# A change to a kernel

A Trainium2 kernel in raw Bass. Each change is traced through the code before it is run; then its result is given, and at the end why.

## The inputs

From the reference program:

~~~python
D_MODEL = 1024
BATCH = 1
SEQ = 512
DEPTH = 4
DEC_BATCH = 8
DEC_SEQ = 4
PAST_LEN = 256
PAGE_SIZE = 128
N_MIXERS = 3
N_HG_LAYERS = (DEPTH + 2) // 3
N_AT_LAYERS = (DEPTH + 1) // 3
N_RW_LAYERS = DEPTH // 3
HG_HEADS = 8
HG_DK = 128
HG_DV = D_MODEL // HG_HEADS
HG_FDIM = HG_HEADS * HG_DK
HG_CHUNK = 64
HG_F_MIN = 1e-30
AT_HEADS = 8
AT_HD = D_MODEL // AT_HEADS // 2
AT_QBLK = 128
SUBLN_EPS = 1e-5
RW_HEAD = 64
RW_HEADS = D_MODEL // RW_HEAD
RW_DECAY_LORA = 64
RW_AAA_LORA = 64
RW_GATE_LORA = 128
RW_GN_EPS = 64e-5
D_FF = 256 * ((8 * D_MODEL + 3 * 256 - 1) // (3 * 256))
RMS_EPS = 1e-6
kernel_name = 'hybrid_hgrn2_diffattn_rwkv7_decode_step'
~~~

The reference program's inputs, by name, type and shape:

~~~text
x_prompt: float32 [1, 512, 1024]
x_sample: float32 [8, 4, 1024]
cache_k: float32 [1, 20, 128, 8, 128]
cache_v: float32 [1, 20, 128, 8, 128]
page_table: int32 [8, 2]
state_hgrn: float32 [2, 8, 8, 128, 128]
state_rwkv: float32 [1, 8, 16, 64, 64]
state_shift: float32 [1, 8, 1024]
norm_mix: float32 [4, 1024]
norm_ffn: float32 [4, 1024]
final_norm: float32 [1024]
ffn_w_in: float32 [4, 1024, 5632]
ffn_w_out: float32 [4, 2816, 1024]
hg_w_in: float32 [2, 1024, 4096]
hg_lb_raw: float32 [4, 1024]
hg_norm: float32 [2, 1024]
hg_w_out: float32 [2, 1024, 1024]
at_w_in: float32 [1, 1024, 3072]
at_lam: float32 [1, 4, 64]
at_subln: float32 [1, 128]
at_w_out: float32 [1, 1024, 1024]
rw_mix: float32 [1, 6, 1024]
rw_w_rkv: float32 [1, 3, 1024, 1024]
rw_w0: float32 [1, 1024]
rw_w1: float32 [1, 1024, 64]
rw_w2: float32 [1, 64, 1024]
rw_a0: float32 [1, 1024]
rw_a1: float32 [1, 1024, 64]
rw_a2: float32 [1, 64, 1024]
rw_g1: float32 [1, 1024, 128]
rw_g2: float32 [1, 128, 1024]
rw_k_k: float32 [1, 1024]
rw_k_a: float32 [1, 1024]
rw_r_k: float32 [1, 16, 64]
rw_ln_w: float32 [1, 1024]
rw_ln_b: float32 [1, 1024]
rw_w_o: float32 [1, 1024, 1024]
~~~

## The kernel

This version passes the check below. Parts that the changes do not touch are left out, as marked.

~~~python
import math
from contextlib import ExitStack
import numpy as np
import concourse.bass as bass
from concourse import mybir
F32 = mybir.dt.float32
I32 = mybir.dt.int32
F32R = mybir.dt.float32r
ALU = mybir.AluOpType
ACT = mybir.ActivationFunctionType
AX = mybir.AxisListType
D = 1024
P = 128
# ... lines 14 to 18 left out
HALF = NT // 2
# ... lines 20 to 35 left out
HD = 64
C2 = 64
N2 = NP_TOK // C2
# ... lines 39 to 47 left out
CONSTS = [("ident", P), ("ones", P), ("blocks", P), ("slopes", HEADS), ("bmask", NB), ("bmask2", NB),
          ("reset", NT), ("strict", C2), ("incl", C2), ("dist", NP_TOK), ("lvl64", 6 * 2 * C2), ("low", C2), ("eye64", C2), ("masks32", 5 * NS_TOK), ("stack", NS_TOK)]
# ... lines 50 to 61 left out
def constants():
# ... lines 63 to 68 left out
    put("ident", np.eye(P))
    put("ones", np.ones((P, P)))
    put("blocks", (i[:, None] // HD == i[None] // HD))
# ... lines 72 to 80 left out
    r[:NP_TOK:C2] = 0
    r[NP_TOK::TB] = 0
    put("reset", np.tile(r, (P, 1)))
    s, u = np.arange(P)[:, None] % C2, np.arange(C2)[None]
# ... lines 85 to 92 left out
        both = np.where(key < PAST, past, np.where(own, -(tt - new % TB).astype(np.float64), NEG))
# ... lines 94 to 101 left out
    lv = np.zeros((P, 6, 2, C2))
# ... lines 103 to 137 left out
        self.tensor, self.size, self.at = tensor, size, 0
# ... lines 139 to 144 left out
    base, at = {}, 0
# ... lines 146 to 153 left out
def build(nc, T, depth=DEPTH):
    UB = unit_bases(depth)
    with ExitStack() as ctx:
        def sb(name, shape, dt=F32):
            return ctx.enter_context(nc.sbuf_tensor(name, shape, dt))
        S = Semaphores(nc, ctx)
# ... lines 160 to 179 left out
        PS = ctx.enter_context(nc.psum_tensor("ps", [P, 8, 512], F32))
# ... lines 181 to 184 left out
        def const(name, rows=P):
# ... lines 186 to 189 left out
        def acc(k):
            return PS[:, 2 * k:2 * k + 2, 0:HALF]
# ... lines 192 to 204 left out
        ar.at = shared
# ... lines 206 to 256 left out
        rw_R, rw_K, rw_V = (ar.take(KC * NT) for _ in range(3))
        rw_hwa, rw_hg = ar.take(NT), ar.take(NT)
        rw_sh = ar.take(KC * 9)
        rw_ls, rw_lg = ([ar.take(P) for _ in range(2)] for _ in range(2))
        rw_lw = rw_R[:, 4 * NT:4 * NT + KC * 256]
        MW = N2 * C2
        rw_p, rw_bc, rw_kn, rw_pp, rw_rn, rw_k2, rw_be, rw_pi = (
# ... lines 264 to 267 left out
        rw_x, rw_xt, rw_zkt, rw_rbt, rw_rkt, rw_vtm, rw_ztm, rw_kptm, rw_bptm = (ar.take(MW) for _ in range(9))
# ... lines 269 to 287 left out
        rw_sq = [ar.take(NT)] * (HEADS - 1) + [rw_rn[0]]
# ... lines 289 to 295 left out
        TM = ("v", "z", "kp", "bp", "tms")
        SMP_MM = ("y", "xy", "hw", "u", "ut")
        SMP_EV = ("y", "hw", "u", "ut")
        NPAIR = N2 // 2
        SMP_AT = NPAIR * C2
        def two_banks(bank, half):
            return PS[:, bank:bank + 2, half * NPAIR * C2:(half + 1) * NPAIR * C2].rearrange("p b (n c) -> p b n c", c=C2)
        def in_order(ap):
            return ap.rearrange("p (n b c) -> p b n c", b=2, c=C2)
        def by_head(ap):
            return ap.rearrange("p (n b c) -> p b n c", b=2, c=C2)
        def block_of(hd, cp):
            return slice(cp * P + hd * C2, cp * P + (hd + 1) * C2)
        def upto(steps, step, h):
            return h * len(steps) + steps.index(step) + 1
        rw_heads = (slice(0, HD), slice(HD, P))
        rw_rows = (slice(0, NS_TOK), slice(HD, HD + NS_TOK))
        rw_under = (slice(NS_TOK, HD), slice(HD + NS_TOK, P))
        def of_pair(area, h, t0=0, t1=NT):
            return area[:, h * NT + t0:h * NT + t1]
# ... lines 316 to 340 left out
        def _(sp):
# ... lines 342 to 353 left out
            def units(src, width, ubase, off, count, first=False):
                def load(i, k, free):
# ... lines 356 to 358 left out
                    sp.dma_start(ring[:, u % 4 * SLOT:u % 4 * SLOT + width],
                                 src[bass.ds(i * 4 + (off + k), 1), :, :].rearrange("a p n -> (a p) n"))\
# ... lines 361 to 369 left out
            def attention_units(layer):
                src, base = T[f"w_mix{layer}"], UB[layer, "mix"]
                def load(h, n, row):
                    u = base + n
                    sp.wait_ge(S("unit_done"), h * 4 + (u - 3))
                    sp.dma_start(ring[:, u % 4 * SLOT:u % 4 * SLOT + D], src[bass.ds(row, 1), :, :].rearrange("a p n -> (a p) n"))\
# ... lines 376 to 405 left out
                for m in range(KC):
# ... lines 407 to 409 left out
                    sp.dma_start(ring[:, at:at + (HEADS - 1) * P].rearrange("p (h n) -> p h n", n=P),
                                 src[6:4 * HEADS - 1:4, :, ms].rearrange("h p n -> p h n")).then_inc(S(f"slot_in{u % 4}"), 16)
                    sp.dma_start(ring[:, at + (HEADS - 1) * P:at + HEADS * P], src[4 * HEADS - 1, :, ms])\
                      .then_inc(S(f"last_in{u % 4}"), 16)
            def rwkv_units(layer):
                src, base = T[f"w_mix{layer}"], UB[layer, "mix"]
                for n in range(3 * HEADS):
# ... lines 417 to 419 left out
                    sp.dma_start(ring[:, u % 4 * SLOT:u % 4 * SLOT + D], src[row, :, :]).then_inc(S(f"slot_in{u % 4}"), 16)
                for m in range(KC):
# ... lines 422 to 426 left out
                    sp.dma_start(ring[:, at:at + (HEADS - 1) * P].rearrange("p (h n) -> p h n", n=P),
                                 src[6:4 * HEADS - 1:4, :, ms].rearrange("h p n -> p h n")).then_inc(S(f"slot_in{u % 4}"), 16)
                    sp.dma_start(ring[:, at + (HEADS - 1) * P:at + HEADS * P], src[4 * HEADS - 1, :, ms])\
# ... lines 430 to 450 left out
        def _(pe):
            def unit(k, a, rhs, blocks=KC, start=True, stop=True):
                for c in range(blocks):
                    for hf in range(2):
                        mm = pe.matmul(PS[:, 2 * a + hf, 0:HALF], slot(k, c), rhs(c, hf),
                                       start=start and c == 0, stop=stop and c == blocks - 1)
                return mm
            def from_h(c, hf):
                return h3[:, c, hf * HALF:(hf + 1) * HALF]
            def loaded(k, i, ubase):
                pe.wait_ge(S(f"slot_in{k}"), i * 16 + 16 * (ubase // 4 + 1))
            def norm(name, a):
                pe.wait_ge(S("norm_acc"), sums(name) + KC - 1)
                for hf in range(2):
                    mm = pe.matmul(PS[:, 2 * a + hf, 0:HALF], const("ones"), nm_acc[:, hf * HALF:(hf + 1) * HALF],
                                   start=True, stop=True)
                mm.then_inc(S("norm_ssq"), 1)
            def norm_part(squares, a, first):
                for hf in range(2):
                    mm = pe.matmul(PS[:, 2 * a + hf, 0:HALF], const("ones"), squares[:, hf * HALF:(hf + 1) * HALF],
                                   start=first, stop=not first, skip_group_check=True)
                return mm
            def folded(name):
                for last in range(2):
# ... lines 475 to 478 left out
                    src = nm_sq[(KC - 1) % 2] if last else nm_acc
                    for q in range(4):
                        mm = pe.matmul(PS[q * 32:(q + 1) * 32, 0, 0:NT // 4], const("ones")[:, 0:32],
                                       src[:, q * (NT // 4):(q + 1) * (NT // 4)], start=not last, stop=bool(last), skip_group_check=True)
# ... lines 483 to 488 left out
            def block_product(a, w, c, hi, lo, start, stop):
                ws = slice(c * P, (c + 1) * P)
                for n, (part, rhs) in enumerate(((wh3[w], hi), (wh3[w], lo), (wl3[w], hi))):
                    for hf in range(2):
                        o = c * NT + hf * HALF
                        mm = pe.matmul(PS[:, 2 * a + hf, 0:HALF], part[:, ws], rhs[:, o:o + HALF],
                                       start=start and n == 0, stop=stop and n == 2)
                return mm
            def feed_forward(layer):
                name = norm_name(layer, "f")
                x_sem, x0 = x_ready(layer, "m")
                def product(a, w, hi, lo, blocks, ready=None, count=0):
                    for c in range(blocks):
                        if ready:
                            pe.wait_ge(S(ready), count + c + 1)
                        mm = block_product(a, w, c, hi, lo, c == 0, c == blocks - 1)
# ... lines 505 to 534 left out
            def hgrn(layer):
# ... lines 536 to 549 left out
                def level_products(n, bank, c, keys, queries):
                    if n < SMALL:
                        for ts in hg_blocks:
                            mm = pe.matmul(PS[ts, bank, c * TILE:(c + 1) * TILE], keys[:, ts], queries[:, ts], start=True, stop=True)
                        return mm
                    w = 1 << (n - 1)
                    for t in range(0, P, 2 * w):
                        mm = pe.matmul(PS[t:t + w, bank, c * w:(c + 1) * w], keys[:, t:t + w], queries[:, t + w:t + 2 * w],
                                       start=True, stop=True)
                    return mm
                def value_turn(h, bank):
                    for c in range(NCH):
                        pe.transpose(PS[:, bank, c * P:(c + 1) * P], hg_v[:, c * P:(c + 1) * P], const("ident"))
                    pe.transpose(PS[0:2 * NS_TOK, bank + 1, 0:P], hg_v[:, NP_TOK:NT + NS_TOK], const("ident")).then_inc(S(L + "vt_mm"), 1)
                def mix(h, more, hand=False):
# ... lines 565 to 596 left out
                    for c in range(NCH):
                        pe.transpose(PS[:, 6, c * P:(c + 1) * P], hg_ks[:, c * P:(c + 1) * P], const("ident"))
                    pe.transpose(PS[0:2 * NS_TOK, 7, 0:P], hg_ks[:, NP_TOK:NT + NS_TOK], const("ident")).then_inc(S(L + "kt_mm"), 1)
# ... lines 600 to 621 left out
                    for b in range(NB):
                        rows = slice(b % 4 * NS_TOK, (b % 4 + 1) * NS_TOK)
                        pe.matmul(PS[rows, 5, P:2 * P], hg_qx[:, b * NS_TOK:(b + 1) * NS_TOK], hg_s0[:, b * P:(b + 1) * P],
                                  start=b < 4, stop=b > 4, skip_group_check=True)
                    pe.matmul(PS[0:NS_TOK, 5, P:2 * P], hg_ats[0:NS_TOK, :], hg_vts[0:NS_TOK, :], start=False, stop=True,
                              skip_group_check=True).then_inc(S(L + "smp_mm"), 1)
# ... lines 628 to 681 left out
            def out_rows(L, h, base, rhs, d, accs):
                for m in range(KC):
# ... lines 684 to 687 left out
                    for hf in range(2):
                        mm = pe.matmul(PS[:, 2 * accs[m % len(accs)] + hf, 0:HALF], slot((base + d) % 4, m),
                                       rhs[:, hf * HALF:(hf + 1) * HALF], start=True, stop=True)
                    mm.then_inc(S(L + "out_mm") if m < KC - 1 else S("unit_done"), 1)
            def attention(layer):
                ident = const("ident")
# ... lines 694 to 734 left out
                def mix(h, more):
# ... lines 736 to 755 left out
                    def turn(n):
# ... lines 757 to 761 left out
                        for kb in range(NCH - n):
                            ks = slice(kb * P, (kb + 1) * P)
                            mm = pe.transpose(PS[:, 6, ks], at_p[n % 2][0][:, ks], ident)
# ... lines 765 to 787 left out
                    for c in range(NCH):
                        pe.transpose(PS[:, 0, c * P:(c + 1) * P], at_v[:, c * P:(c + 1) * P], ident)
                    pe.transpose(PS[0:NS_TOK, 1, 0:P], at_v[:, NP_TOK:NT], ident).then_inc(S("at_vt_mm"), 1)
# ... lines 791 to 827 left out
                    for half in range(2):
                        hs = slice(half * P, (half + 1) * P)
                        pe.matmul(PS[:, 6, hs], at_atn[0:NS_TOK, hs], at_vts[0:NS_TOK, :], start=True, stop=False,
                                  skip_group_check=True)
                        for pg in range(PAGES):
                            for g in range(4):
                                o, k0 = (half * PAGES + pg) * 16 + g * TB, ((4 * half + g) * PAGES + pg) * P
                                mm = pe.matmul(PS[NS_TOK * g:NS_TOK * g + TB, 6, hs], at_att[:, o:o + TB], at_vc[:, k0:k0 + P],
                                               start=False, stop=pg == PAGES - 1, skip_group_check=True)
# ... lines 837 to 839 left out
                    for c in range(NCH):
                        pe.transpose(PS[:, 7, c * P:(c + 1) * P], at_os[:, c * P:(c + 1) * P], ident)
                    for half in range(2):
                        mm = pe.transpose(PS[:, 6, (2 + half) * P:(3 + half) * P],
                                          at_os[:, NP_TOK + half * P:NP_TOK + (half + 1) * P], ident)
# ... lines 845 to 852 left out
                out_block(1, KC - 1)
                for m in range(2, KC):
                    for c in range(KC):
                        out_block(m, c)
            def rwkv(layer):
                base = UB[layer, "mix"]
                ident, blocks = const("ident"), const("blocks")
                folded(norm_name(layer, "m"))
                def unit_block(n, c):
                    k, h = n // HEADS, n % HEADS
                    if c == 0:
                        pe.wait_ge(S("rw_wl"), n + 1)
                        if n >= 2:
                            pe.wait_ge(S("rw_ev"), n - 1)
                    if h == 0 or n == 1:
                        pe.wait_ge(S("rw_hl"), KC * k + c + 1)
                    mm = block_product(n % 2, n % 2, c, hh, hl, c == 0, c == KC - 1)
                    if c == KC - 1:
                        mm.then_inc(S("unit_done"), 1)
                    elif h == HEADS - 1 and k < 2:
                        mm.then_inc(S("rw_free"), 1)
                def unit_all(n):
                    for c in range(KC):
                        unit_block(n, c)
                def over_tokens(a, w, src):
# ... lines 878 to 883 stand in the diff
                            cs = slice((2 * cp + par) * C2, (2 * cp + par + 1) * C2)
                            mm = pe.matmul(PS[rw_heads[par], bank + hd, (NPAIR * half + cp) * C2:(NPAIR * half + cp + 1) * C2],
                                           a[rw_heads[hd], cs], b[rw_heads[hd], cs], start=True, stop=True, skip_group_check=True)
                    return mm
                def by_token(*products):
                    for cp in range(NPAIR):
                        for hd in range(2):
                            at = block_of(hd, cp)
                            for bank, a, b, turned in products:
                                for par in range(2):
                                    rows = rw_heads[par]
                                    mm = pe.matmul(PS[rw_heads[1 - par if turned else par], bank, at], a[rows, at], b[rows, at],
                                                   start=True, stop=True, skip_group_check=True)
                    return mm
                def to_feature(bank, half, a, b, first=False, last=False):
                    for cp in range(NPAIR):
                        for par, hd in ((0, 0), (1, 1), (1, 0), (0, 1)):
                            rows, at = rw_heads[par], block_of(hd, cp)
                            mm = pe.matmul(PS[rw_heads[hd], bank + par, (NPAIR * half + cp) * C2:(NPAIR * half + cp + 1) * C2],
                                           a[rows, at], b[rows, at], start=first and cp == 0, stop=last, skip_group_check=True)
                    return mm
                def hidden_wa():
                    pe.wait_ge(S("rw_xm"), KC + 2)
                    pe.wait_ge(S("rw_lw_in"), 16)
                    for c in range(KC):
                        for hf in range(2):
                            o = c * NT + hf * HALF
                            pe.matmul(PS[0:HD, 4 + hf, 0:HALF], rw_lw[:, c * 256:c * 256 + HD], rw_K[:, o:o + HALF],
                                      start=c == 0, stop=c == KC - 1)
                            mm = pe.matmul(PS[HD:P, 4 + hf, 0:HALF], rw_lw[:, c * 256 + HD:c * 256 + P], rw_V[:, o:o + HALF],
                                           start=c == 0, stop=c == KC - 1)
                    mm.then_inc(S("rw_lora_mm"), 1)
                def hidden_g():
                    pe.wait_ge(S("rw_xm"), KC + 3)
                    for c in range(KC):
                        for hf in range(2):
                            o = c * NT + hf * HALF
                            mm = pe.matmul(PS[:, 6 + hf, 0:HALF], rw_lw[:, c * 256 + P:(c + 1) * 256], rw_K[:, o:o + HALF],
                                           start=c == 0, stop=c == KC - 1)
                    mm.then_inc(S("rw_lora_mm"), 1)
                def key_norm(n, a):
# ... lines 925 to 946 stand in the diff
                        pe.wait_ge(S("rw_prep"), upto(PREP, "ops", n))
                        pe.wait_ge(S("rw_prep_ev"), upto(PREP_EV, "a", n))
                        if n >= 2:
                            pe.wait_ge(S("rw_gn_ev"), upto(GN_EV, "rt", n - 2))
                    if k == 2:
                        pe.wait_ge(S("rw_prep"), upto(PREP, "bonus", n))
                    if k == 4:
                        pe.wait_ge(S("rw_masked"), upto(MASKED, "x", n))
                    pairs = ((rw_be[s], rw_pp[s]), (rw_pp[s], rw_be[s]), (rw_k2[s], rw_pp[s]),
                             (rw_be[s], of_pair(rw_R, n)), (rw_k2[s], of_pair(rw_R, n)))
                    if k < 5:
                        by_feature(k % 4 // 2 * 2, k % 2, *pairs[k]).then_inc(S("rw_mat_mm"), 1)
                        return
                    for m, (a, b) in enumerate(pairs):
                        for hd, rows, under in zip(rw_heads, rw_rows, rw_under):
                            at, out = (4, under) if m == 3 else (m, rows)
                            mm = pe.matmul(PS[out, 1, SMP_AT + at * NS_TOK:SMP_AT + (at + 1) * NS_TOK], a[hd, NP_TOK:NT], b[hd, NP_TOK:NT],
                                           start=True, stop=True)
                    mm.then_inc(S("rw_mat_mm"), 1)
                def turn(h, k):
                    s = h % 2
                    src = (of_pair(rw_V, h), rw_pp[s], rw_bc[s], rw_kn[s])
                    if k == 0:
                        pe.wait_ge(S("rw_masked"), upto(MASKED, "rbt", h))
                    if k >= 2:
# ... lines 972 to 981 stand in the diff
                                at, out = (2, under) if m == 3 else (m, rows)
                                mm = pe.matmul(PS[out, bank, at * HD:(at + 1) * HD], src[m][hd, NP_TOK:NT], ident[hd, hd],
                                               start=True, stop=True)
                    mm.then_inc(S("rw_tm_mm"), 1)
                def sample_inverse(h):
                    s = h % 2
                    pe.wait_ge(S("rw_s_inv"), 2 * h + 1)
                    if h:
                        pe.wait_ge(S("rw_state"), h)
                    for rows in rw_rows:
                        mm = pe.matmul(PS[rows, 5, 0:NS_TOK], rw_mls[s][rows, :], rw_xs[s][rows, :], start=True, stop=True)
                    mm.then_inc(S("rw_smp_mm"), 1)
                def sample_inverse_2(h):
                    s = h % 2
                    pe.wait_ge(S("rw_smp_ev"), upto(SMP_EV, "y", h))
                    for rows in rw_rows:
                        mm = pe.matmul(PS[rows, 5, NS_TOK:2 * NS_TOK], rw_ys[s][rows, :], rw_xts[s][rows, :], start=True, stop=True)
                    mm.then_inc(S("rw_smp_mm"), 1)
                def sample_hw(h):
                    s = h % 2
                    pe.wait_ge(S("rw_tm_ev"), upto(TM, "tms", h))
                    pe.wait_ge(S("rw_s_inv"), 2 * h + 2)
                    for rows, hd in zip(rw_rows, rw_heads):
                        pe.matmul(PS[rows, 5, 128:128 + HD], rw_ms[s][rows, 2 * NS_TOK:3 * NS_TOK], rw_tms[s][rows, 0:HD],
                                  start=True, stop=True)
                    for rows, hd in zip(rw_rows, rw_heads):
                        mm = pe.matmul(PS[hd, 5, 192:192 + NS_TOK], rw_tms[s][rows, HD:2 * HD], rw_xts[s][rows, :],
                                       start=True, stop=True)
                    mm.then_inc(S("rw_smp_mm"), 1)
                def sample_u(h, part):
                    s = h % 2
                    if part == 0:
                        pe.wait_ge(S(f"rw_s0_in{s}"), 16 * (h // 2 + 1))
                        for rows, hd in zip(rw_rows, rw_heads):
                            pe.matmul(both_sides(PS[hd, 7, 0:2 * NS_TOK], 0), rw_hvs[s][rows, :], by_sample(rw_xts[s][rows, :]), start=True, stop=False,
                                      skip_group_check=True)
                    for b in range(part * NB // 2, (part + 1) * NB // 2):
                        bs = slice(b * 2 * TB, (b + 1) * 2 * TB)
                        for hd in rw_heads:
                            mm = pe.matmul(PS[hd, 7, bs], rw_st0[s][hd, b * HD:(b + 1) * HD], rw_wr[s][hd, bs],
                                           start=False, stop=True, skip_group_check=True)
                    if part == 1:
                        mm.then_inc(S("rw_smp_mm"), 1)
                def sample_turn(h):
                    s = h % 2
                    pe.wait_ge(S("rw_smp_ev"), upto(SMP_EV, "u", h))
                    for under, hd in zip(rw_under, rw_heads):
                        mm = pe.matmul(PS[under, 7, 64:64 + HD], rw_ufm[s][hd, :], ident[hd, hd], start=False, stop=True, skip_group_check=True)
                    mm.then_inc(S("rw_smp_mm"), 1)
                def sample_out(h):
                    s = h % 2
                    pe.wait_ge(S("rw_smp_ev"), upto(SMP_EV, "ut", h))
                    for hd in rw_heads:
                        mm = pe.matmul(both_sides(PS[hd, 7, 0:2 * NS_TOK], 1), rw_tms[s][hd, 0:HD], by_sample(rw_ms[s][hd, 4 * NS_TOK:5 * NS_TOK]),
                                       start=False, stop=True, skip_group_check=True)
                    mm.then_inc(S("rw_o_mm"), 1)
                def sample_state(h):
                    s = h % 2
                    pe.wait_ge(S("rw_vx"), h + 1)
                    pe.wait_ge(S("rw_st"), N2 * (h + 1))
                    pe.wait_ge(S("rw_op_ev"), h + 1)
                    for hd in rw_heads:
                        mm = pe.matmul(PS[hd, 5, :], rw_tms[s][hd, 2 * HD:3 * HD], rw_vx[s][hd, :], start=True, stop=True)
                    mm.then_inc(S("rw_dss_mm"), 1)
                def mean(g):
# ... lines 1047 to 1057 stand in the diff
                    pe.wait_ge(S(f"rw_lg_in{g % 2}"), 16 * (g // 2 + 1))
                    over_tokens(0, rw_lg[g % 2], rw_hg).then_inc(S("rw_g_mm"), 1)
                def pair(h):
                    s, n, g = h % 2, h + 1, h - 1
                    more, former = n < HEADS, g >= 0
                    r = of_pair(rw_R, h)
                    def level(lv, *more_products):
                        if lv == 1:
                            pe.wait_ge(S("rw_x0"), h + 1)
                            if h:
                                pe.wait_ge(S("rw_op_ev"), h)
                        else:
                            pe.wait_ge(S("rw_x_ev"), (INV - 1) * h + lv - 1)
                        x = rw_z[0] if lv == 1 else rw_x
                        return by_token((4, rw_mt[s], x, lv > 1), *more_products)
                    def level_2(lv):
                        pe.wait_ge(S("rw_y_ev"), INV * h + lv)
                        if lv > 1:
                            pe.wait_ge(S("rw_xt_ev"), INV * h + lv - 1)
                        elif h:
                            pe.wait_ge(S("rw_o_ev"), h)
                        z, xt = rw_z[lv], rw_z0t if lv == 1 else rw_xt
                        turned = lv == 1 or lv == INV
                        products = [(7, z, xt, turned)]
                        if lv < INV:
# ... lines 1083 to 1110 left out
                    level(5, (6, rw_zkt, rw_vtm, False)).then_inc(S("rw_y_mm"), 1)
# ... lines 1112 to 1115 left out
                    to_feature(4, 0, rw_kptm, rw_vtm, first=True)
                    to_feature(4, 1, rw_vtm, rw_rkt)
                    pe.wait_ge(S("rw_xt_ev"), INV * h + INV)
                    by_token((6, rw_xt, rw_hv[s], False)).then_inc(S("rw_post_mm"), 1)
                    by_token((7, rw_xt, rw_ztm, False)).then_inc(S("rw_post_mm"), 1)
                    pe.wait_ge(S("rw_post_ev"), 2 * h + 1)
                    to_feature(4, 0, rw_bptm, rw_nu)
                    to_feature(4, 1, rw_nu, rw_rbt).then_inc(S("rw_s_mm"), 1)
                    pe.wait_ge(S("rw_post_ev"), 2 * h + 2)
                    to_feature(6, 0, rw_w[s], rw_bptm, first=True, last=True)
# ... lines 1126 to 1130 left out
                    def prompt_out(c):
                        for hd in rw_heads:
                            mm = pe.matmul(PS[hd, 4 + c % 2, (NPAIR + c // 2) * C2:(NPAIR + c // 2 + 1) * C2], rw_st[s][hd, (c - 1) * HD:c * HD],
                                           r[hd, c * C2:(c + 1) * C2], start=False, stop=True, skip_group_check=True)
                        return mm
                    for c in range(1, N2):
                        cs, st = slice(c * C2, (c + 1) * C2), rw_st[s][:, (c - 1) * HD:c * HD]
# ... lines 1138 to 1140 left out
                        bank, at = 4 + c % 2, c // 2 * C2
                        for hd in rw_heads:
                            mm = pe.matmul(PS[hd, bank, at:at + C2], rw_at[s][hd, cs], st[hd, :], start=False, stop=True, skip_group_check=True)
# ... lines 1144 to 1215 left out
        def _(act):
            def square(name, src, c):
                if c > 2:
                    act.wait_ge(S("norm_acc"), sums(name) + c - 2)
                act.activation(nm_sq[c % 2] if c else nm_acc, src[:, c, :], ACT.Square).then_inc(S("norm_sq"), 1)
# ... lines 1221 to 1228 left out
            def high(L, gain, src, dst, c):
                act.activation(dst[:, c * NT:(c + 1) * NT], src[:, c, :], ACT.Copy, scale=vec3[:, gain, c:c + 1])\
# ... lines 1231 to 1303 left out
            def hgrn(layer):
# ... lines 1305 to 1323 left out
                def value_turned(h, bank):
                    act.wait_ge(S(L + "vt_mm"), h + 1)
                    act.activation(hg_vt, PS[:, bank, :], ACT.Copy)
                    act.activation(hg_vts[0:2 * NS_TOK, :], PS[0:2 * NS_TOK, bank + 1, 0:P], ACT.Copy).then_inc(S(L + "vt_ev"), 1)
# ... lines 1328 to 1378 left out
            def attention(layer):
# ... lines 1380 to 1391 left out
                def mix(h, more):
# ... lines 1393 to 1405 left out
                    def square_sum(n, bank, at):
                        act.activation(at_sq, PS[:, bank, at * P:(at + 1) * P], ACT.Square, accum_out=c_ssq[:, n:n + 1])
# ... lines 1408 to 1471 left out
            def rwkv(layer):
# ... lines 1473 to 1475 left out
                def high_part(src, c):
                    act.activation(hh[:, c * NT:(c + 1) * NT], of_pair(src, c), ACT.Copy).then_inc(S("rw_hh"), 1)
                def unit(n):
# ... lines 1479 to 1482 left out
                        act.wait_ge(S("rw_lora_mm"), 2)
                    act.activation(halves(of_pair((rw_R, rw_K, rw_V)[n // HEADS], n % HEADS)), acc(n % 2), ACT.Copy)\
                       .then_inc(S("rw_ev"), 1)
                def key_square(n):
                    act.wait_ge(S("rw_prep"), upto(PREP, "kn", n))
                    act.activation(rw_rn[n % 2], rw_kn[n % 2], ACT.Square).then_inc(S("rw_prep_ev"), 1)
                def key_root(n, a):
                    act.wait_ge(S("rw_prep_mm"), upto(PREP_MM, "kn", n))
                    act.activation(halves(rw_rn[n % 2]), acc(a), ACT.Sqrt).then_inc(S("rw_prep_ev"), 1)
                def decay(n, a):
                    act.wait_ge(S("rw_prep_mm"), upto(PREP_MM, "w", n))
                    if n >= 2:
                        act.wait_ge(S("rw_state"), n - 1)
                    act.activation(halves(rw_p[n % 2]), acc(a), ACT.Sigmoid, bias=vec3[:, V_W0, n:n + 1]).then_inc(S("rw_prep_ev"), 1)
                def rate(n, a):
                    act.wait_ge(S("rw_prep_mm"), upto(PREP_MM, "a", n))
                    act.activation(halves(rw_be[n % 2]), acc(a), ACT.Sigmoid, bias=vec3[:, V_A0, n:n + 1]).then_inc(S("rw_prep_ev"), 1)
                def exps(n):
                    s = n % 2
                    act.wait_ge(S("rw_prep"), upto(PREP, "bc", n))
                    act.activation(rw_p[s], rw_bc[s], ACT.Exp, scale=-KAPPA)
                    act.activation(rw_pi[s], rw_bc[s], ACT.Exp, scale=KAPPA)
                    act.activation(rw_pp[s], rw_pp[s], ACT.Exp, scale=-KAPPA).then_inc(S("rw_prep_ev"), 1)
                def matrix(n):
                    act.wait_ge(S("rw_mat_mm"), upto(MAT, "m", n))
                    act.activation(by_head(rw_mt[n % 2]), two_banks(0, 0), ACT.Copy).then_inc(S("rw_mt_ev"), 1)
# ... lines 1509 to 1517 stand in the diff
                            last = act.activation(rw_tms[s][hd, 2 * HD:3 * HD], PS[hd, bank, 2 * HD:3 * HD], ACT.Copy)
                    last.then_inc(S("rw_tm_ev"), 1)
                def level(h, lv):
                    act.wait_ge(S("rw_xy_mm"), INV * h + lv)
                    if lv < INV:
                        act.activation(rw_x, PS[:, 6, :], ACT.Copy).then_inc(S("rw_x_ev"), 1)
                    act.activation(rw_xt, PS[:, 7, :], ACT.Copy).then_inc(S("rw_xt_ev"), 1)
                def sample_y(h):
                    act.wait_ge(S("rw_smp_mm"), upto(SMP_MM, "y", h))
                    for rows in rw_rows:
                        last = act.activation(rw_ys[h % 2][rows, :], PS[rows, 5, 0:NS_TOK], ACT.Copy)
                    last.then_inc(S("rw_smp_ev"), 1)
                def sample_hw(h):
                    act.wait_ge(S("rw_smp_mm"), upto(SMP_MM, "hw", h))
                    for rows in rw_rows:
                        act.activation(rw_hvs[h % 2][rows, :], PS[rows, 5, 128:128 + HD], ACT.Copy)
                    act.wait_ge(S("rw_prep"), upto(PREP, "ops", h))
                    act.activation(both_sides(rw_wr[h % 2], 1), by_sample(of_pair(rw_R, h, NP_TOK, NT)), ACT.Copy)
                    act.activation(both_sides(rw_wr[h % 2], 0), by_sample(PS[:, 5, 192:192 + NS_TOK]), ACT.Copy).then_inc(S("rw_smp_ev"), 1)
                def sample_u(h):
                    act.wait_ge(S("rw_smp_mm"), upto(SMP_MM, "u", h))
                    act.activation(by_sample(rw_ufm[h % 2]), both_sides(PS[:, 7, 0:2 * NS_TOK], 0), ACT.Copy).then_inc(S("rw_smp_ev"), 1)
                def sample_turned(h):
                    act.wait_ge(S("rw_smp_mm"), upto(SMP_MM, "ut", h))
# ... lines 1542 to 1544 left out
                def centre_square(g):
                    act.wait_ge(S("rw_oc"), g + 1)
                    act.wait_ge(S("rw_yb"), g)
                    act.activation(rw_sq[g], of_pair(rw_R, g), ACT.Square).then_inc(S("rw_gn_ev"), 1)
                def variance_root(g, a):
                    act.wait_ge(S("rw_gn_mm"), upto(GN_MM, "var", g))
                    act.activation(halves(rw_sq[g]), acc(a), ACT.Sqrt, scale=1.0 / HD, bias=c_gn).then_inc(S("rw_gn_ev"), 1)
                def gates(g):
                    act.wait_ge(S("rw_g_mm"), g + 1)
                    act.activation(halves(of_pair(rw_V, g)), acc(0), ACT.Copy).then_inc(S("rw_g_ev"), 1)
                def pair(h):
                    s, n, g = h % 2, h + 1, h - 1
                    more, former = n < HEADS, g >= 0
                    def state(c):
# ... lines 1559 to 1561 left out
                        act.activation(rw_st[s][:, c * HD:(c + 1) * HD], PS[:, 4 + c % 2, c // 2 * C2:c // 2 * C2 + HD], ACT.Copy)\
# ... lines 1563 to 1610 left out
                    act.activation(in_order(of_pair(rw_R, h, 0, NP_TOK)), two_banks(4, 1), ACT.Copy).then_inc(S("rw_op_ev"), 1)
                    act.wait_ge(S("rw_o_mm"), h + 1)
                    act.activation(by_sample(of_pair(rw_R, h, NP_TOK, NT)), both_sides(PS[:, 7, 0:2 * NS_TOK], 1), ACT.Copy).then_inc(S("rw_o_ev"), 1)
# ... lines 1614 to 1618 left out
                for c in range(KC):
                    act.wait_ge(S("rw_xm"), c + 1)
                    high_part(rw_K, c)
# ... lines 1622 to 1626 left out
                act.activation(halves(rw_hwa[0:HD, :]), PS[0:HD, 4:6, 0:HALF], ACT.Tanh).then_inc(S("rw_hidden"), 1)
                act.activation(halves(rw_hwa[HD:P, :]), PS[HD:P, 4:6, 0:HALF], ACT.Copy).then_inc(S("rw_hidden"), 1)
# ... lines 1629 to 1658 left out
                high_part(rw_R, 0)
                high_part(rw_R, 1)
                variance_root(last, 1)
                for c in range(2, KC - 1):
                    high_part(rw_R, c)
                out_split(1)
                act.wait_ge(S("rw_yb"), HEADS)
                high_part(rw_R, KC - 1)
# ... lines 1667 to 1690 left out
        def _(dve):
# ... lines 1692 to 1707 left out
            def low(L, count, gain, src, hi, lo, c):
                cs = slice(c * NT, (c + 1) * NT)
                dve.wait_ge(S(L + "hh"), count + c + 1)
                dve.scalar_tensor_tensor(lo[:, cs], src[:, c, :], vec3[:, gain, c:c + 1], hi[:, cs].bitcast(F32),
# ... lines 1712 to 1794 left out
            def hgrn(layer):
# ... lines 1796 to 1799 left out
                def evict(h, k):
# ... lines 1801 to 1803 left out
                    last = dve.tensor_tensor(halves(dst), acc(k % 2), halves(rstd[:, :]), ALU.mult)
                    if k == 2:
                        last = dve.tensor_tensor(hg_v[:, NT:NT + NS_TOK], PS[:, 1, HALF - NS_TOK:HALF], rstd[:, NP_TOK:NT], ALU.mult)
# ... lines 1807 to 1844 left out
                def mix(h, more, hand=False):
# ... lines 1846 to 1853 left out
                    for n in range(LEVELS):
# ... lines 1855 to 1888 left out
                        if n < SMALL:
                            cp = dve.copy_predicated(
# ... lines 1891 to 1893 left out
                        else:
                            w = 1 << (n - 1)
                            for t in range(0, P, 2 * w):
                                cp = dve.tensor_copy(at3[t:t + w, :, t + w:t + 2 * w],
                                                     PS[t:t + w, 4 + n % 2, 0:NCH * w].rearrange("p (c t) -> p c t", c=NCH))
                        if n == LEVELS - 1:
                            cp.then_inc(S(L + "at"), 1)
# ... lines 1901 to 1982 left out
            def attention(layer):
# ... lines 1984 to 2015 left out
                def mix(h, more):
# ... lines 2017 to 2094 left out
                    for n0, n1, bank in ((0, NCH, 7), (NCH, NCH + 2, 6)):
                        last = dve.tensor_tensor(at_os[:, n0 * P:n1 * P].rearrange("p (n v) -> p n v", v=P),
                                                 PS[:, bank, 0:(n1 - n0) * P].rearrange("p (n v) -> p n v", v=P),
# ... lines 2098 to 2121 left out
            def rwkv(layer):
# ... lines 2123 to 2125 left out
                def mat(ap):
                    return ap.rearrange("p (n c) -> p n c", c=C2)
                def every(mask):
                    return mask.unsqueeze(1).to_broadcast([P, N2, C2])
                def lvl(n, upper, rows=slice(0, P), w=C2):
                    o = CO["lvl64"][0] + (2 * n + upper) * C2
# ... lines 2132 to 2134 left out
                def mixed(mix, dst, c):
                    return dve.scalar_tensor_tensor(of_pair(dst, c), o3[:, c, :], vec3[:, V_RWMIX + mix, c:c + 1], h3[:, c, :],
                                                    ALU.mult, ALU.add)
                def low_part(src, k, c):
                    cs = slice(c * NT, (c + 1) * NT)
                    dve.wait_ge(S("rw_hh"), KC * k + c + 1)
                    dve.tensor_tensor(hl[:, cs], of_pair(src, c), hh[:, cs].bitcast(F32), ALU.subtract).then_inc(S("rw_hl"), 1)
                def keys(n):
                    dve.tensor_scalar(rw_kn[n % 2], of_pair(rw_K, n), gain(V_KK, n), None, ALU.mult).then_inc(S("rw_prep"), 1)
                def key_norm(n, hf):
                    rn = rw_rn[n % 2][:, hf * HALF:(hf + 1) * HALF]
                    if hf == 0:
                        dve.wait_ge(S("rw_prep_ev"), upto(PREP_EV, "kn_rt", n))
                        dve.tensor_scalar(rw_rn[n % 2], rw_rn[n % 2], 1e-12, None, ALU.max)
# ... lines 2149 to 2156 left out
                def rates(n):
                    s = n % 2
                    k = of_pair(rw_K, n)
                    dve.wait_ge(S("rw_prep_ev"), upto(PREP_EV, "a", n))
                    dve.tensor_scalar(rw_k2[s], rw_be[s], -1.0, gain(V_KA, n), ALU.add, ALU.mult)
                    dve.tensor_tensor(rw_kn[s], rw_kn[s], rw_rn[s], ALU.mult)
# ... lines 2163 to 2166 left out
                    dve.scalar_tensor_tensor(k, of_pair(rw_R, n), gain(V_RK, n), rw_k2[s], ALU.mult, ALU.mult)\
                       .then_inc(S("rw_prep"), 1)
                def operands(n):
                    s = n % 2
                    r = of_pair(rw_R, n)
# ... lines 2172 to 2177 left out
                def bonus(n, a):
                    dve.wait_ge(S("rw_prep_mm"), upto(PREP_MM, "bonus", n))
                    dve.tensor_tensor(halves(of_pair(rw_K, n)), acc(a), halves(of_pair(rw_V, n)), ALU.mult).then_inc(S("rw_prep"), 1)
                def chunk_ends(n):
                    p = rw_p[n % 2]
                    return (chunks(p[:, 0:NP_TOK], N2, C2)[:, :, C2 - 1:C2], chunks(p[:, NP_TOK:NT], NB, TB)[:, :, TB - 1:TB])
                def ends(n):
# ... lines 2185 to 2187 left out
                    for dst, src in ((rw_bc[s], rw_k2[s]), (rw_kn[s], rw_be[s])):
                        dve.tensor_tensor(chunks(dst[:, 0:NP_TOK], N2, C2), chunks(src[:, 0:NP_TOK], N2, C2),
                                          pc.to_broadcast([P, N2, C2]), ALU.mult)
                        last = dve.tensor_tensor(chunks(dst[:, NP_TOK:NT], NB, TB), chunks(src[:, NP_TOK:NT], NB, TB),
                                                 pcs.to_broadcast([P, NB, TB]), ALU.mult)
                    last.then_inc(S("rw_prep"), 1)
                def picked_by_head(n, upper):
                    return lvl(n, upper).bitcast(I32).unsqueeze(1).unsqueeze(1).to_broadcast([P, 2, NPAIR, C2])
                def picked(n, upper):
                    return lvl(n, upper).bitcast(I32).unsqueeze(1).to_broadcast([P, N2, C2])
                def first_level(n):
                    dve.wait_ge(S("rw_mt_ev"), n + 1)
                    dve.copy_predicated(by_head(rw_z[0]), picked_by_head(0, 0), two_banks(0, 1)).then_inc(S("rw_masked"), 1)
# ... lines 2201 to 2207 left out
                def masked(n, step, dst, bank, half, mask):
                    dve.wait_ge(S("rw_mat_mm"), upto(MAT, step, n))
                    dve.tensor_tensor(by_head(dst), two_banks(bank, half),
                                      const(mask).unsqueeze(1).unsqueeze(1).to_broadcast([P, 2, NPAIR, C2]), ALU.mult)\
                       .then_inc(S("rw_masked"), 1)
                def sample_masked(n):
                    o = CO["masks32"][0]
                    dve.wait_ge(S("rw_mat_mm"), upto(MAT, "smp", n))
                    for rows, at, end in [(rows, 0, 3) for rows in rw_rows] + [(hd, 4, 5) for hd in rw_heads]:
                        last = dve.tensor_tensor(rw_ms[n % 2][rows, at * NS_TOK:end * NS_TOK],
# ... lines 2218 to 2232 left out
                def sample_second_level(h):
                    s = h % 2
                    dve.wait_ge(S("rw_smp_mm"), upto(SMP_MM, "xy", h))
                    for rows in rw_rows:
                        last = dve.tensor_tensor(rw_xts[s][rows, :], rw_xts[s][rows, :], PS[rows, 5, NS_TOK:2 * NS_TOK], ALU.add)
                    last.then_inc(S("rw_s_inv"), 1)
                def spread(dst, src):
                    return dve.tensor_tensor(dst.rearrange("p (b v) -> p b v", b=NB), src.unsqueeze(1).to_broadcast([P, NB, HD]),
# ... lines 2241 to 2248 left out
                def centred(g):
                    o = halves(of_pair(rw_R, g))
                    dve.wait_ge(S("rw_gn_mm"), upto(GN_MM, "mu", g))
                    dve.scalar_tensor_tensor(o, acc(1), -1.0 / HD, o, ALU.mult, ALU.add).then_inc(S("rw_oc"), 1)
                def normed(g):
                    o = of_pair(rw_R, g)
                    dve.wait_ge(S("rw_gn_ev"), upto(GN_EV, "rt", g))
                    dve.reciprocal(rw_sq[g], rw_sq[g])
                    dve.drain()
                    dve.scalar_tensor_tensor(o, o, gain(V_LNW, g), rw_sq[g], ALU.mult, ALU.mult)
                def gated(g):
                    o = of_pair(rw_R, g)
                    dve.drain()
                    dve.scalar_tensor_tensor(o, o, gain(V_LNB, g), of_pair(rw_K, g), ALU.add, ALU.add)
                    dve.drain()
                    dve.wait_ge(S("rw_g_ev"), g + 1)
                    dve.tensor_tensor(o, o, of_pair(rw_V, g), ALU.mult).then_inc(S("rw_yb"), 1)
                def pair(h):
# ... lines 2267 to 2295 left out
                    dve.tensor_tensor(mat(rw_at[s]), eye, pc.to_broadcast([P, N2, C2]), ALU.mult)
# ... lines 2297 to 2300 left out
                    dve.tensor_tensor(in_order(rw_at[s]), in_order(rw_at[s]), two_banks(6, 0), ALU.add)
                    r = in_order(of_pair(rw_R, h, 0, NP_TOK))
                    dve.tensor_tensor(r, r, two_banks(6, 1), ALU.add).then_inc(S("rw_rd"), 1)
# ... lines 2304 to 2327 left out
                for c in range(KC):
# ... lines 2329 to 2337 left out
                    if c:
                        low_part(rw_K, 0, c - 1)
                    dve.drain()
                    mixed(0, rw_K, c).then_inc(S("rw_xm"), 1)
                low_part(rw_K, 0, KC - 1)
# ... lines 2343 to 2352 left out
                mix_all(3, rw_K)
# ... lines 2354 to 2357 left out
                mix_all(5, rw_K)
# ... lines 2359 to 2401 left out
                for c in range(KC - 1):
                    low_part(rw_R, 3, c)
# ... lines 2404 to 2406 left out
                low_part(rw_R, 3, KC - 1)
# ... lines 2408 to 2463 left out
        def _(pool):
# ... lines 2465 to 2507 left out
            def rwkv(layer):
# ... lines 2509 to 2511 left out
                def hidden_weights(h):
                    pool.dma_start(rw_ls[h % 2][0:HD, :], T["rw_w2"][h, :, :]).then_inc(S(f"rw_ls_in{h % 2}"), 16)
                    pool.dma_start(rw_ls[h % 2][HD:P, :], T["rw_a2"][h, :, :]).then_inc(S(f"rw_ls_in{h % 2}"), 16)
# ... lines 2515 to 2526 left out
                for h in range(HEADS):
                    if h + 2 < HEADS:
                        pool.wait_ge(S("rw_prep_mm"), upto(PREP_MM, "a", h))
# ... lines 2530 to 2561 left out
    rows = [a["norm_mix"], a["norm_ffn"], a["final_norm"][None], a["hg_norm"], a["rw_mix"][0]]
# ... lines 2563 to 2616 left out
def kernel(**inputs):
# ... lines 2618 to 2622 left out
    T = {k[3:]: nc.dram_tensor(k, v.shape, mybir.dt.from_np(v.dtype), kind="ExternalInput").ap()
         for k, v in arrays.items()}
    for k, shape in OUTS.items():
        T[k] = nc.dram_tensor(f"out_{k}", shape, F32, kind="ExternalOutput").ap()
# ... lines 2627 to 2629 left out
~~~

## The check

Each version is built for the chip and then run in the instruction-level simulator with its race detector on. The run must end, and the outputs must be finite and agree with the reference within bounds. A version can fail by a data race, a semaphore race, a deadlock, NaN or inf, wrong values, a read of memory that it has not written, or a refusal by the build. The simulator fills memory that was never written with NaN and refuses most reads of bytes that still belong to an earlier tile. The race detector takes semaphore waits and drains, with what follows from them, as order. Queue order serves between TensorE's matmuls and transposes, except in the row-tile case below; on another engine it does not order a compute instruction's write after an earlier compute instruction's read, whatever the distance. It also counts as data races, when nothing orders them, two engines on one PSUM bank and 32-partition quadrant, reads included; two matmuls from different row tiles of one tiling mode into one bank and quadrant; and two Pool instructions in which different Q7 cores both read or both write the same 16 partitions, the cores being counted from each operand's start partition. A wait on an engine's compute instruction covers its earlier compute instructions. Most reads of SBUF or PSUM bytes last written under another tensor's name are refused, padding included.

## Change 1, to the kernel above

~~~diff
--- before.py
+++ after.py
@@ -878,6 +878,18 @@
                     for hf in range(2):
                         mm = pe.matmul(PS[:, 2 * a + hf, 0:HALF], w, src[:, hf * HALF:(hf + 1) * HALF], start=True, stop=True)
                     return mm
+                def over_heads(a, src):
+                    for hf in range(2):
+                        for hd in rw_heads:
+                            mm = pe.matmul(PS[hd, 2 * a + hf, 0:HALF], blocks[hd, hd], src[hd, hf * HALF:(hf + 1) * HALF],
+                                           start=True, stop=True, skip_group_check=True)
+                    return mm
+                def from_hidden(a, w, rows):
+                    for hf in range(2):
+                        for hd in rw_heads:
+                            mm = pe.matmul(PS[hd, 2 * a + hf, 0:HALF], w[rows, hd], rw_hwa[rows, hf * HALF:(hf + 1) * HALF],
+                                           start=True, stop=True, skip_group_check=True)
+                    return mm
                 def by_feature(bank, half, a, b):
                     for cp in range(NPAIR):
                         for par, hd in ((0, 0), (1, 1), (1, 0), (0, 1)):
@@ -925,22 +937,22 @@
                     pe.wait_ge(S("rw_prep_ev"), upto(PREP_EV, "kn_sq", n))
                     if n:
                         pe.wait_ge(S("rw_masked"), upto(MASKED, "smp", n - 1))
-                    over_tokens(a, blocks, rw_rn[n % 2]).then_inc(S("rw_prep_mm"), 1)
+                    over_heads(a, rw_rn[n % 2]).then_inc(S("rw_prep_mm"), 1)
                 def decay(n, a):
                     if n:
                         pe.wait_ge(S("rw_prep_ev"), upto(PREP_EV, "kn_rt", n))
                     else:
                         pe.wait_ge(S("rw_hidden"), 3)
                     pe.wait_ge(S(f"rw_ls_in{n % 2}"), 32 * (n // 2 + 1))
-                    over_tokens(a, rw_ls[n % 2][0:HD, :], rw_hwa[0:HD, :]).then_inc(S("rw_prep_mm"), 1)
+                    from_hidden(a, rw_ls[n % 2], rw_heads[0]).then_inc(S("rw_prep_mm"), 1)
                 def rate(n, a):
                     pe.wait_ge(S("rw_prep_ev"), upto(PREP_EV, "w", n))
-                    over_tokens(a, rw_ls[n % 2][HD:P, :], rw_hwa[HD:P, :]).then_inc(S("rw_prep_mm"), 1)
+                    from_hidden(a, rw_ls[n % 2], rw_heads[1]).then_inc(S("rw_prep_mm"), 1)
                 def bonus(n, a):
                     pe.wait_ge(S("rw_prep"), upto(PREP, "rk", n))
                     if n >= 2:
                         pe.wait_ge(S("rw_oc"), n - 1)
-                    over_tokens(a, blocks, of_pair(rw_K, n)).then_inc(S("rw_prep_mm"), 1)
+                    over_heads(a, of_pair(rw_K, n)).then_inc(S("rw_prep_mm"), 1)
                 def matrix(n, k):
                     s = n % 2
                     if k == 0:
@@ -972,10 +984,13 @@
                         pe.wait_ge(S("rw_tm_ev"), upto(TM, TM[k - 2], h))
                     if k == 2:
                         pe.wait_ge(S("rw_prep"), upto(PREP, "ends", h))
-                    bank = 3 - k % 2
+                    bank = 3
                     if k < 4:
                         for cp in range(NPAIR):
-                            mm = pe.transpose(PS[:, bank, cp * P:(cp + 1) * P], src[k][:, cp * P:(cp + 1) * P], ident)
+                            for par, hd in ((0, 0), (1, 1), (1, 0), (0, 1)):
+                                rows, at = rw_heads[hd], (NPAIR * (k % 2) + cp) * C2
+                                mm = pe.matmul(PS[rw_heads[par], 2 + hd, at:at + C2], src[k][rows, (2 * cp + par) * C2:(2 * cp + par + 1) * C2],
+                                               ident[rows, rows], start=True, stop=True, skip_group_check=True)
                     else:
                         for m in range(4):
                             for hd, rows, under in zip(rw_heads, rw_rows, rw_under):
@@ -1047,11 +1062,11 @@
                     pe.wait_ge(S("rw_o_ev"), g + 1)
                     if g < HEADS - 1:
                         pe.wait_ge(S("rw_tm_ev"), upto(TM, "tms", g + 1))
-                    over_tokens(1, blocks, of_pair(rw_R, g)).then_inc(S("rw_gn_mm"), 1)
+                    over_heads(1, of_pair(rw_R, g)).then_inc(S("rw_gn_mm"), 1)
                 def variance(g, a):
                     pe.wait_ge(S("rw_gn_ev"), upto(GN_EV, "sq", g))
                     pe.wait_ge(S("rw_g_ev"), g + 1)
-                    over_tokens(a, blocks, rw_sq[g]).then_inc(S("rw_gn_mm"), 1)
+                    over_heads(a, rw_sq[g]).then_inc(S("rw_gn_mm"), 1)
                 def gates(g):
                     if g + 2 < HEADS:
                         pe.wait_ge(S("rw_prep_ev"), upto(PREP_EV, "a", g + 2))
@@ -1509,9 +1524,9 @@
                 def turned(h, k):
                     s = h % 2
                     act.wait_ge(S("rw_tm_mm"), upto(TM, TM[k], h))
-                    bank = 3 - k % 2
+                    bank = 3
                     if k < 4:
-                        last = act.activation((rw_vtm, rw_ztm, rw_kptm, rw_bptm)[k], PS[:, bank, :], ACT.Copy)
+                        last = act.activation(by_head((rw_vtm, rw_ztm, rw_kptm, rw_bptm)[k]), two_banks(2, k % 2), ACT.Copy)
                     else:
                         for rows, hd in zip(rw_rows, rw_heads):
                             act.activation(rw_tms[s][rows, 0:2 * HD], PS[rows, bank, 0:2 * HD], ACT.Copy)
~~~

### Trace

1. The diff, in order:
   - New helpers `over_heads` and `from_hidden`: each full-width product into `acc(a)` (banks 2a, 2a+1, HALF columns) becomes 64x64 products per head.
   - `key_norm`, `decay`, `rate`, `bonus`: they call the new helpers; waits and `rw_prep_mm` increments are unchanged.
   - PE `turn(h, k)`: for k < 4, four transposes into one bank `3 - k % 2` become sixteen identity matmuls into banks 2 and 3, half `k % 2`. For k = 4, bank 3 is kept.
   - `mean`, `variance`: `over_heads` on bank pairs 1 and a.
   - ACT `turned(h, k)`: for k < 4 it reads `two_banks(2, k % 2)` into `by_head(...)`. For k = 4 it reads bank 3.

2. `over_heads` values. `blocks` is 1 where `i // HD` agree, so its off-diagonal 64x64 blocks are zero. Replacing the K=128 product by `blocks[hd, hd]` against `src[hd, ...]`, written to `PS[hd, ...]`, gives the same per-head sums. For hd = 0 the operands start at partition 0 and the output at 0; for hd = 1 all start at 64. Do two row tiles meet in one bank and quadrant? Row tile 0 writes quadrants 0-1 and row tile 64 writes quadrants 2-3, so no. `start=True` clears only written quadrants, as the Trainium skill's PSUM page says, so hd = 1 leaves hd = 0's bits alone.

3. `from_hidden`. For `decay`, rows are 0:64 for both heads: `w[0:64, 0:64]` goes to partitions 0:64 and `w[0:64, 64:128]` to 64:128. That is the old K=64, M=128 product split by column. For `rate`, both column tiles use rows 64:128. Each call has one row tile. Could `rate` (row tile 64) collide with `decay` (row tile 0) in the same `acc(a)`? `rate` waits `rw_prep_ev` to "w", the ACT Sigmoid that read decay's product, so the decay matmuls have finished. Could `decay` collide with `key_norm`'s row tile 64 part? For n > 0 it waits "kn_rt", the Sqrt that read key_norm's product. For n = 0 it waits `rw_hidden` 3, and the a values are in omitted lines; a shared bank there would already have been an unordered overwrite of a product still to be read by `key_root`. These hunks raise no printed conflict.

4. `mean` waits `rw_o_ev` and "tms" of g+1 before writing banks 2 and 3. `variance` waits "sq", made after `centred` consumed the mean. Both keep their waits, and their split is per quadrant.

5. `turn` values. NP_TOK = 512 and C2 = 64 give N2 = 8, NPAIR = 4 and halves of 256 columns. For cp = 0, (par, hd) = (1, 0): source rows 0:64, tokens 64:128, go to `PS[64:128, 2, 0:64]` for k = 0. The last, cp = 3, (0, 1): rows 64:128, tokens 384:448, go to `PS[0:64, 3, 192:256]`. For k = 1 the columns become 256:512. The old layout had column `cp*128 + hd*64 + f` at partition `par*64 + t`. `by_head` splits the destination as (n b c), with b = hd and n = cp, and `two_banks` has bank b and block n. The element mapping is identical, so values agree.

6. Row tiles inside one turn. Bank 2 is written only from source rows 0:64 and bank 3 only from rows 64:128. Although each bank receives all four quadrants, a single row tile writes it, so the loop is clean within itself. Identity operands are fp32 in SBUF and the outputs have at most 64 columns.

7. Entry to the turns. Does turn 0, which now also touches bank 2, meet a reader of the matrices there? It waits "rbt" in MASKED. `by_feature(k % 4 // 2 * 2, ...)` puts matrices 2 and 3 in banks 2 and 3, and the rbt mask is of that group. The wait precedes both banks' writes, so the wider footprint is covered at entry as far as these lines show.

8. Consecutive turns. Is ACT still reading a bank that the next turn writes? For h = 0, turn 0 writes banks 2 and 3 columns 0:256 and increments `rw_tm_mm` to 1. ACT `turned(0, 0)` waits only for 1, then reads `PS[:, 2:4, 0:256]` and increments `rw_tm_ev`. Turn 1 has no wait in its own body: `k == 0` and `k >= 2` both fail. It writes `PS[:, 2:4, 256:512]` on all four quadrants. The columns differ, but bank and quadrant are the same, and the PSUM page says disjoint columns of a bank still collide. Before, turn 0 used bank 3 and turn 1 bank 2, so no such wait was needed.

9. Middle trip, turn 2: it waits `rw_tm_ev` to `TM[0]`, value 1 at h = 0. By that wait alone, `turned(0, 1)`, which reads banks 2 and 3 half 1, may still be running while turn 2 writes half 0 of both. The same holds for turn 3 against `turned(0, 2)`.

10. Last trip, turn 4: it waits "kp", value 3. It writes bank 3 columns 0:256 on all quadrants while, by that wait alone, `turned(0, 3)` may be reading banks 2 and 3 half 1. Formerly bp was in bank 2 and tms in bank 3. In addition, turn 3 wrote bank 3 quadrants 0-1 from row tile 64, and turn 4's hd = 0 products write those quadrants from row tile 0. Queue order does not serve across row tiles there, though whether the two count as one tiling mode is unclear.

11. Can something between the calls order them? `level(lv)` for lv > 1 waits `rw_x_ev`, and ACT `level` increments it. If every `turned(h, k)` is queued on ACT ahead of the level whose event PE awaits before turn k+1, the pair would be ordered, since a wait on an engine's compute instruction covers its earlier compute instructions. The call placement is in omitted lines on both engines. The printed protocol, a lag of two, was made for alternating banks and does not itself order a lag of one.

12. Matrices share halves of banks too, but their ACT and DVE readers wait on named MAT steps, one of them through `rw_mt_ev`, and that list is omitted, so that arrangement does not settle the turns.

13. Forecast: arithmetic, layout and operands hold. The fault met first would be turn 1's write to banks 2 and 3 against ACT's read of turn 0, with the same pattern for k = 2, 3 and 4. It is a PSUM bank conflict unless the unseen interleaving with the inverse levels serialises each turn. A data race is the likelier result, with moderate certainty.

Verdict before the run: it fails with a data race (chance of passing: 42 in 100).

### Result

The version failed with a data race.

~~~text
PsumBankConflict: PSUM bank conflict (core 0): Activation READ(ps) and the earlier PE WRITE(ps) both use PSUM bank 2, partitions 0-31, and nothing orders them: the earlier instruction is PE instruction #12951 and engine Activation is only synchronized with PE instructions through #12938.
Prior Instruction I-8596 :  PE Matmult out=[dt.float32@ps_set+1472:[[4096, 64], [1, 64]]] in=[dt.float32@consts_set:[[2680, 64], [1, 64]], dt.float32@o_set+2016:[[4352, 64], [1, 64]]] start_tensor_calc=True stop_tensor_calc=True tile_size=(64, 64) tile_position=(0, 0) 
Current Instruction I-19795 : ACT Activation wait:S[rw_tm_mm]>=1 out=[dt.float32@arena_set+3584:[[29104, 128], [64, 2], [128, 4], [1, 64]]] in=[dt.float32@ps_set+1024:[[4096, 128], [512, 2], [1, 256]], 0, 1, 0] func=ActivationFunctionType.Copy  update:S[rw_tm_ev]++1
~~~

## Trying a fix

Step 8 found it: Activation's read at ps+1024, waiting for rw_tm_mm>=1, is turned(0, 0). PE #12951 writes ps+1472, bank 2 column 448, from turn(0, 1). Each turn needs TM[k - 1], which also mends the places of steps 9 and 10.

~~~diff
--- before.py
+++ after.py
@@ -981,6 +981,6 @@
                     if k == 0:
                         pe.wait_ge(S("rw_masked"), upto(MASKED, "rbt", h))
-                    if k >= 2:
-                        pe.wait_ge(S("rw_tm_ev"), upto(TM, TM[k - 2], h))
+                    if k >= 1:
+                        pe.wait_ge(S("rw_tm_ev"), upto(TM, TM[k - 1], h))
                     if k == 2:
                         pe.wait_ge(S("rw_prep"), upto(PREP, "ends", h))
~~~

Each turn now starts after ACT has read the one before, so reads and writes of banks 2 and 3 are ordered, turn 4's row tiles included. Counts stay as they were. The risk is a deadlock: if ACT's left-out order puts a level that PE feeds after turn k ahead of turned(h, k - 1), the tighter wait never ends. Matching call orders on both engines are likelier. A bank conflict in the left-out calls may also remain. Chance of passing: 66 in 100.

The patched version passed the check.

The run confirms that the patch cures the race and that no deadlock follows; it was not run on a chip. The forecast's call order was a guess at left-out lines. "Each turn" is too wide: turn 0 still waits only for "rbt", and the patch starts at `k >= 1`. All 64x64 products stay. What goes is the overlap of PE's next turn with ACT's read of the one before.

## Why change 1 failed

The deciding rule is on the Trainium skill's PSUM page and in the message: two engines may not use one bank and quadrant unordered. The page measured the error on trn2 even at disjoint columns, where colliding reads mostly got wrong data, so on a chip this read can go wrong when the accesses overlap (not run). Before the change, `bank = 3 - k % 2` alternated the banks, so the wait for `TM[k - 2]` covered the last read of the bank about to be written.

The trace in hindsight. The forecast was right, and step 8 decided it with the very pair reported. Step 10 is false in "writes bank 3 columns 0:256": the k = 4 products use `at` 0, 1 and 2 (m = 3 goes to 2), so 3·64 = 192 columns, 0:192. The bank conflict argued there does not depend on that width, since bank 3 and all its quadrants are still written; the failing run did not test it.

Step 11's open doubt, that left-out inverse levels might order the turns, is settled for turns 0 and 1 at h = 0: nothing does. Steps 3, 7 and 12 rested partly on left-out lines. Steps 9 and 10 name possible later conflicts of the same kind, not reported by the failing run and still open to left-out waits; the patched version has neither, nor step 10's row-tile doubt, since turn 4 there waits for the read that follows turn 3.

To carry over. When a change makes alternating-bank products write both banks and separates them by columns only, recount each wait's lag: a reader of one column half must be ordered against the next write to the other half of the same bank and quadrant.
